# A change to a kernel

A Trainium2 kernel in Tile. Each change is traced through the code before it is run; then its result is given, and at the end why.

## The inputs

From the reference program:

~~~python
D_MODEL = 1024
BATCH = 1
SEQ = 256
DEPTH = 2
N_META = 16
MIX_WIDTH = 512
N_BRANCH = 3
N_Q_HEADS = 8
N_KV_HEADS = 2
HEAD_DIM = 64
Q_GROUP = N_Q_HEADS // N_KV_HEADS
WINDOW = 128
BLOCK = 128
ROPE_THETA = 10000.0
SSM_GROUP_SIZE = 16
SSM_GROUPS = MIX_WIDTH // SSM_GROUP_SIZE
SSM_STATE = 64
DT_MIN = 1e-3
DT_MAX = 1e-1
POOL_WINDOWS = (2, 4, 8, 16)
POOL_GROUP = MIX_WIDTH // len(POOL_WINDOWS)
D_FF = 4 * D_MODEL
EPS = 1e-6
NEG_INF = -1e30
Q_W = N_Q_HEADS * HEAD_DIM
KV_W = N_KV_HEADS * HEAD_DIM
OFF_Q = 0
OFF_K = OFF_Q + Q_W
OFF_V = OFF_K + KV_W
OFF_SSM = OFF_V + KV_W
OFF_POOL = OFF_SSM + MIX_WIDTH
OFF_GATE = OFF_POOL + MIX_WIDTH
D_IN = OFF_GATE + N_BRANCH * D_MODEL
kernel_name = "hybrid_gated_swa_s5_pool_encoder"
~~~

The reference program's inputs, by name, type and shape:

~~~text
x: float32 [1, 256, 1024]
meta_tokens: float32 [16, 1024]
norm_mix: float32 [2, 1024]
w_in: float32 [2, 1024, 4864]
attn_sink: float32 [2, 8]
ssm_lam_re: float32 [2, 2, 32, 64]
ssm_lam_im: float32 [2, 2, 32, 64]
ssm_log_dt: float32 [2, 2, 32]
ssm_b_re: float32 [2, 2, 32, 64, 16]
ssm_b_im: float32 [2, 2, 32, 64, 16]
ssm_c_re: float32 [2, 2, 32, 16, 64]
ssm_c_im: float32 [2, 2, 32, 16, 64]
ssm_d: float32 [2, 512]
ssm_glu_w: float32 [2, 512, 512]
ssm_glu_b: float32 [2, 512]
pool_w: float32 [2, 4, 128, 128]
pool_scale: float32 [2, 512]
w_branch: float32 [2, 3, 512, 1024]
w_out: float32 [2, 1024, 1024]
norm_mlp: float32 [2, 1024]
w_up: float32 [2, 1024, 4096]
w_down: float32 [2, 4096, 1024]
norm_final: float32 [1024]
~~~

## The kernel

This version passes the check below. Parts that the changes do not touch are left out, as marked.

~~~python
import math
from contextlib import ExitStack
import numpy as np
import concourse.bass as bass
import concourse.tile as tile
from concourse import mybir
from concourse._compat import with_exitstack
F32 = mybir.dt.float32
F32R = mybir.dt.float32r
I32 = mybir.dt.int32
AF = mybir.ActivationFunctionType
ALU = mybir.AluOpType
PSUM = bass.MemoryType.PSUM
DRAM = bass.MemoryType.DRAM
P = 128
D = 1024
KT = 8
NT = 272
NM = 16
DEPTH = 2
G = 32
LG = DEPTH * G
T = 4
C = NT // T
HC = C // 2
EPS = 1e-6
MAGIC = 12582912.0
# ... lines 28 to 33 left out
BOOST = 25.0
STEPS = 2
CAP = 2.0
FLAG = 12
LAGT = 5
# ... lines 39 to 42 left out
LAGP = 3
# ... lines 44 to 47 left out
SLAG = 1
ULAG = 3
WARM = 5
TB = 4
WINDOWS = (2, 4, 8, 16)
TWO_PI = 6.283185
C_ID, C_ONE, C_J, C_SW, C_EDGE, C_MASK, C_MMETA = 0, 128, 256, 291, 419, 483, 1027
C_W = 1299
B_B, B_C, B_M, B_COS, B_SIN, B_RHO = 0, 1024, 2304, 2560, 2840, 3120
B_W = 3392
def _r(ap):
    return ap.bitcast(F32R)
@with_exitstack
def encoder(ctx: ExitStack, tc: tile.TileContext, a: dict, out: bass.AP):
    nc = tc.nc
    V, S, PO, SY = nc.vector, nc.scalar, nc.gpsimd, nc.sync
# ... lines 64 to 66 left out
        def matmul(*args, **kw):
            i = nc.tensor.matmul(*args, **kw)
            return tc.keep_in_program_order(i) if late else i
        @staticmethod
        def transpose(*args, **kw):
            i = nc.tensor.transpose(*args, **kw)
            return tc.keep_in_program_order(i) if late else i
    cp = ctx.enter_context(tc.tile_pool(name="cp", bufs=1))
    wp = ctx.enter_context(tc.tile_pool(name="wp", bufs=1))
    sp = ctx.enter_context(tc.tile_pool(name="sp", bufs=1))
    pm = ctx.enter_context(tc.tile_pool(name="pm", bufs=1, space=PSUM))
    dp = ctx.enter_context(tc.tile_pool(name="dp", bufs=1, space=DRAM))
    h = cp.tile([P, KT, NT], F32, name="h")
    xh = cp.tile([P, KT, NT], F32, name="xh")
    xl = cp.tile([P, KT, NT], F32, name="xl")
    consts = cp.tile([P, C_W], F32, name="consts")
    vecs = cp.tile([P, 76], F32, name="vecs")
    ident = consts[:, C_ID : C_ID + P]
# ... lines 85 to 87 left out
    def gain(n, k):
        return vecs[:, n * KT + k : n * KT + k + 1]
    def glu_b(l, m):
        return vecs[:, 40 + 4 * l + m : 41 + 4 * l + m]
    def pscale(l, m):
        return vecs[:, 48 + 4 * l + m : 49 + 4 * l + m]
    def slots(i, name):
        return cp.tile([P, 8, NT], F32, tag=f"slots{i}", name=name, bufs=1)
    ys = {}
    def ybuf(b, t):
        return ys[b][:, t, :], ys[b][:, 4 + t, :]
    def mm_tile(name):
        return pm.tile([P, 512], F32, tag="mm", name=name, bufs=3)
    def aux_tile(name):
        return pm.tile([P, 512], F32, tag="aux", name=name, bufs=2)
    def tmp(name):
        return sp.tile([P, NT], F32, tag="tmp", name=name, bufs=TB)
    pin = tc.keep_in_program_order
    chunks = []
    made = {}
    def plan(ap, split=True):
        chunks.append((ap, split))
        return len(chunks) - 1
    AHEAD = 3
    WHOLE = {(0, 0), (0, 2)}
    def need(i, ahead=AHEAD, pinned=False):
        for j in range(len(made), min(i + ahead + 1, len(chunks))):
            ap, split = chunks[j]
            raw = wp.tile([P, 8, P], F32, tag="raw", name=f"raw{j}", bufs=3)
            SY.dma_start(raw[:, : ap.shape[1], :], ap)
            hi, lo = None, raw
            if split:
                hi = wp.tile([P, 8, P], F32, tag="hi", name=f"hi{j}", bufs=3)
                lo = wp.tile([P, 8, P], F32, tag="lo", name=f"lo{j}", bufs=3)
# ... lines 122 to 126 left out
        hi, lo = made[i]
        return [(hi[:, b, :] if hi is not None else None, lo[:, b, :]) for b in range(8)]
    def product(ps, ws, xs, start=True, stop=True):
        n = len(ws)
        for i, ((wh, wl), (xa, xb)) in enumerate(zip(ws, xs)):
            TE.matmul(ps, _r(wh), _r(xa), start=start and i == 0, stop=False)
            TE.matmul(ps, _r(wh), _r(xb), start=False, stop=False)
            TE.matmul(ps, _r(wl), _r(xa), start=False, stop=stop and i == n - 1)
    ORDER = ((0, 1, 2, 3), (2, 3, 0, 1))
# ... lines 136 to 163 left out
        def __init__(self, gen, rate, first=False):
            self.gen, self.rate, self.wait, self.credit = gen, rate, 0, 0.0
            side.insert(0 if first else len(side), self)
        def step(self):
            late.append(1)
            try:
                cost, self.wait = next(self.gen)
                self.credit -= cost
            except StopIteration:
                side.remove(self)
            late.pop()
        def run(self, rate):
            self.wait -= 1
            self.credit = min(self.credit + rate, max(rate, CAP))
            while self in side and self.wait <= 0 and self.credit > 0:
                self.step()
        def finish(self):
            while self in side:
                self.step()
    def pump(boost=0.0):
        for e in list(side):
            e.run(boost or e.rate)
    def first_pumps(after):
        with tc.issue_after(after):
            for _ in range(STEPS):
                pump()
    ssq = cp.tile([P, NT], F32, name="ssq")
    def squares(k, t0):
        hk = h[:, k, t0:]
        if k == 0:
            S.activation(ssq[:, t0:], hk, AF.Square)
        else:
            sq = tmp(f"sq{k}")
            S.activation(sq[:, t0:], hk, AF.Square)
            if k == KT - 1:
                return sq
            V.tensor_add(ssq[:, t0:], ssq[:, t0:], sq[:, t0:])
    def feed(n, k, t0):
        hk = h[:, k, t0:]
        S.activation(_r(xh[:, k, t0:]), hk, AF.Copy, scale=gain(n, k))
        V.scalar_tensor_tensor(
            _r(xl[:, k, t0:]), hk, gain(n, k), xh[:, k, t0:], ALU.mult, ALU.subtract
        )
        return squares(k, t0)
    eps = cp.tile([P, 1], F32, name="eps")
    PO.memset(eps, EPS)
    S.activation(ssq[:, 0:1], eps, AF.Abs_reciprocal_sqrt)
    def stats(name, t0, parts=None):
        parts = parts or [ssq]
        ps = aux_tile(f"ss_{name}")[:, t0:NT]
        for i, p_ in enumerate(parts):
            TE.matmul(ps, ones, p_[:, t0:], start=i == 0, stop=i == len(parts) - 1)
        y = sp.tile([P, NT], F32, tag="rstd", name=f"rstd_{name}", bufs=2)
        x, t = tmp(f"nx_{name}")[:, t0:], tmp(f"nt_{name}")[:, t0:]
        yy = y[:, t0:]
        S.activation(yy, ps, AF.Abs_reciprocal_sqrt, scale=1.0 / D, bias=eps)
# ... lines 220 to 227 left out
    par = {}
    space = []
    def st(n=1):
        k = next(k for k, (_, o) in enumerate(space) if o + n * G <= _.shape[1])
        t_, o = space[k]
        space[k] = (t_, o + n * G)
        t_ = t_[:, o : o + n * G]
        return t_ if n == 1 else t_.rearrange("p (n g) -> p n g", n=n)
    def exp_acc(x):
        k, r, p, k1, e = st(), st(), st(), st(), st()
        V.tensor_scalar(x, x, -170.0, 100.0, ALU.max, ALU.min)
        V.tensor_scalar(k, x, 1.4426950408889634, MAGIC, ALU.mult, ALU.add)
        V.tensor_scalar(k, k, -MAGIC, None, ALU.add)
        V.scalar_tensor_tensor(r, k, -0.693359375, x, ALU.mult, ALU.add)
        V.scalar_tensor_tensor(r, k, 2.12194440e-4, r, ALU.mult, ALU.add)
        V.tensor_scalar(p, r, 1.0 / 40320.0, None, ALU.mult)
        for d in (5040.0, 720.0, 120.0, 24.0, 6.0, 2.0, 1.0):
            V.scalar_tensor_tensor(p, p, 1.0 / d, r, ALU.add, ALU.mult)
        V.tensor_scalar(p, p, 1.0, None, ALU.add)
        V.tensor_scalar(k1, k, 0.5, MAGIC, ALU.mult, ALU.add)
        V.tensor_scalar(k1, k1, -MAGIC, None, ALU.add)
        V.tensor_tensor(k, k, k1, ALU.subtract)
        for q in (k1, k):
            V.tensor_scalar(q, q, 127.0, 8388608.0, ALU.add, ALU.mult)
            V.tensor_copy(e.bitcast(I32), q)
            V.tensor_tensor(p, p, e, ALU.mult)
        return p
    def twice(c, s, co, so, w):
        V.scalar_tensor_tensor(so, s, 2.0, c, ALU.mult, ALU.mult)
        V.scalar_tensor_tensor(w, s, -2.0, s, ALU.mult, ALU.mult)
        V.tensor_scalar(co, w, 1.0, None, ALU.add)
    lams = {}
    def params_load(l, eng):
        if l == 0:
            space[:] = [(slots(3, "scratch").rearrange("p s n -> p (s n)"), 0)]
        else:
            space[:] = [
                (sp.tile([P, 1024], F32, tag=f"b{i}", name=f"scratch{i}", bufs=1), 0) for i in (1, 2)
            ]
        lams[l] = st(3)
        eng.dma_start(lams[l], a["lam"][l])
    def ssm_params(l):
# ... lines 270 to 273 left out
        mt = st(4)
        if not par:
            par.update(
                f4=cp.tile([P, G], F32, name="f4"),
                f=cp.tile([P, 2, G], F32, name="f"),
                gt=cp.tile([P, 2, 4, G], F32, name="gt"),
                bz=cp.tile([P, 2, 4, 80], F32, name="bz"),
                ub=cp.tile([P, 2, 4, 2, C], F32, name="ub"),
                rhos=cp.tile([P, DEPTH, G], F32, name="rhos"),
            )
            PO.memset(par["bz"], 0.0)
            PO.memset(par["ub"], 0.0)
        f4, f, gt = par["f4"], par["f"], par["gt"]
        rho = par["rhos"][:, l]
        dt = exp_acc(lam[:, 2])
        yield 3.0, 0
# ... lines 290 to 294 left out
        V.tensor_tensor(mt[:, 1], mag, mag, ALU.mult)
        V.tensor_tensor(mt[:, 0], mt[:, 1], mag, ALU.mult)
        V.memset(mt[:, 3], 1.0)
        V.tensor_tensor(rho, mt[:, 1], mt[:, 1], ALU.mult)
        yield 3.0, 0
        k, z, s_, c_, w = st(), st(), st(), st(), st()
        V.tensor_scalar(k, th, 1.0 / (2 * math.pi), MAGIC, ALU.mult, ALU.add)
        V.tensor_scalar(k, k, -MAGIC, None, ALU.add)
# ... lines 303 to 308 left out
        V.tensor_tensor(f4, f4, k, ALU.subtract)
        V.tensor_scalar(th, th, 0.25, None, ALU.mult)
        V.tensor_tensor(z, th, th, ALU.mult)
        V.tensor_scalar(s_, z, 1.0 / 362880, None, ALU.mult)
        for d in (-1.0 / 5040, 1.0 / 120, -1.0 / 6):
            V.scalar_tensor_tensor(s_, s_, d, z, ALU.add, ALU.mult)
        V.scalar_tensor_tensor(s_, s_, 1.0, th, ALU.add, ALU.mult)
        V.tensor_scalar(c_, z, -1.0 / 3628800, None, ALU.mult)
        for d in (1.0 / 40320, -1.0 / 720, 1.0 / 24, -0.5):
            V.scalar_tensor_tensor(c_, c_, d, z, ALU.add, ALU.mult)
        V.tensor_scalar(c_, c_, 1.0, None, ALU.add)
        yield 3.0, 0
        ct, sn = st(4), st(4)
# ... lines 322 to 346 left out
        yield 2.0, 0
        ffd = dp.tile([P, 2, P], F32, name=f"ffd{l}")
        ff = st(8).rearrange("p (c s) g -> p c s g", c=2)
        for ri in range(2):
            u1, u2 = st(4), st(4)
            V.tensor_tensor(u1, ct, f[:, ri : ri + 1].to_broadcast([P, 4, G]), ALU.mult)
            V.tensor_tensor(u2, sn, f[:, 1 - ri : 2 - ri].to_broadcast([P, 4, G]), ALU.mult)
            V.tensor_tensor(u1, u1, u2, ALU.add if ri == 0 else ALU.subtract)
            for lo in (0, 64):
                for b in range(2):
                    o = ff[lo : lo + 64, ri].rearrange("p s (q b r) -> p s q b r", q=4, b=2)
# ... lines 358 to 364 left out
        ps = aux_tile(f"fft{l}")
        fs = temp(f"fs{l}")[:, : 2 * P]
        for ri in range(2):
# ... lines 368 to 371 left out
        S.dma_start(ffd.rearrange("p c n -> p (c n)"), fs)
        par["ffd", l] = ffd
        yield 0.2, 0
        for e in range(4):
            m_ = rho if e == 3 else mt[:, 2 - e]
            for ri, tr in ((0, ct), (1, sn)):
                V.tensor_tensor(gt[0:64, ri, e], m_[0:64], tr[0:64, e], ALU.mult)
                V.tensor_tensor(gt[64:, ri, 3 - e], m_[64:], tr[64:, e], ALU.mult)
        yield 1.5, 0
    def temp(name):
        return sp.tile([P, 2 * NT], F32, tag="te", name=name, bufs=3)
    prepared = {}
    def prepare(l, q, bun):
        g0 = 8 * q
        nm = f"{l}_{q}"
        fb = par["f"][:, :, g0 : g0 + 8]
        bz, gt = par["bz"], par["gt"]
        b1 = sp.tile([P, 1024], F32, tag="b1", name=f"b1{nm}", bufs=1)
        b2 = sp.tile([P, 1024], F32, tag="b2", name=f"b2{nm}", bufs=1)
        cc = sp.tile([P, 256], F32, tag="cc", name=f"cc{nm}", bufs=1)
        bc = sp.tile([P, 256], F32, tag="bc", name=f"bc{nm}", bufs=1)
        fd = par["ffd", l].rearrange("(s q b r) c n -> q b s (r c n)", s=T, q=4, b=2)
        SY.dma_start(cc, a["c_col"][l, q])
        SY.dma_start(bc, a["b_col"][l, q])
# ... lines 396 to 403 left out
        f4 = par["f4"][:, g0 : g0 + 8].unsqueeze(2).to_broadcast([P, 8, HC + 1])
# ... lines 405 to 408 left out
        S.activation(rr, ang, AF.Sin, scale=TWO_PI / 2)
        S.activation(rr, rr, AF.Square)
        S.activation(bun[:, B_COS : B_COS + 280], rr, AF.Copy, scale=-2.0, bias=1.0)
        rho = bun[:, B_RHO : B_RHO + 272].rearrange("p (g j) -> p g j", g=8)
        rh = par["rhos"][:, l, g0 : g0 + 8].unsqueeze(2).to_broadcast([P, 8, HC])
        S.activation(rho, rh, AF.Copy)
        PO.memset(rho[:, :, 0], 0.0)
        yield 1.0, 0
        cv = cc.rearrange("p (c g n) -> p c g n", c=2, g=8)
        cs = bun[:, B_C : B_C + 1280].rearrange("p (c g m) -> p c g m", c=2, g=8)
        cg = bun[:, B_C : B_C + 1280].rearrange("p (c g e n) -> p c g e n", c=2, g=8, e=5)
        S.activation(cg[:, 0, :, 0], cv[:, 0], AF.Copy)
        S.activation(cg[:, 1, :, 0], cv[:, 1], AF.Copy, scale=-1.0)
        ge = [
            gt[:, x, :, g0 : g0 + 8].rearrange("p e g -> p g e").unsqueeze(3).to_broadcast([P, 8, 4, 16])
            for x in range(2)
        ]
        ce = [cv[:, c].unsqueeze(2).to_broadcast([P, 8, 4, 16]) for c in range(2)]
        for c in range(2):
            te = temp(f"tc{nm}{c}")[:, :512]
            o = cg[:, c, :, 1:]
            V.tensor_tensor(o, ce[c], ge[0], ALU.mult)
            V.tensor_tensor(te.rearrange("p (g e n) -> p g e n", g=8, e=4), ce[1 - c], ge[1], ALU.mult)
            ow, tw = cs[:, c, :, 16:], te.rearrange("p (g m) -> p g m", g=8)
            if c == 0:
                V.tensor_tensor(ow, ow, tw, ALU.subtract)
            else:
                V.scalar_tensor_tensor(ow, ow, -1.0, tw, ALU.mult, ALU.subtract)
            yield 1.8, 0
        b1v, b2v = (x.rearrange("p (r c n) -> p r c n", r=4, c=2) for x in (b1, b2))
        bm = bun[:, B_B : B_B + 1024].rearrange("p (r c n) -> p r c n", r=4, c=2)
        bv = bc.rearrange("p (c g n) -> p c g n", c=2, g=8)
        td = dp.tile([16, 8, 7, 16], F32, name=f"td{nm}")
        for hb in range(2):
            gs = slice(4 * hb, 4 * hb + 4)
            te = temp(f"tq{nm}{hb}")
            t1v, t2v = (
                te[:, 128 * x : 128 * x + 128].rearrange("p (c g n) -> p c g n", c=2, g=4)
                for x in range(2)
            )
            for tv, x in ((t1v, 0), (t2v, 1)):
                fx = fb[:, x : x + 1, gs].unsqueeze(3).to_broadcast([P, 2, 4, 16])
                V.tensor_tensor(tv, bv[:, :, gs], fx, ALU.mult)
            V.tensor_tensor(bz[:, 0, :, 64:80], t1v[:, 0], t2v[:, 1], ALU.subtract)
            V.tensor_tensor(bz[:, 1, :, 64:80], t1v[:, 1], t2v[:, 0], ALU.add)
            S.activation(bz[0:64, :, :, 0:16], bz[0:64, :, :, 64:80], AF.Copy)
            S.activation(bz[64:, :, :, 32:48], bz[64:, :, :, 64:80], AF.Copy)
            tz = temp(f"tz{nm}{hb}")[0:16]
            dd = tz[:, 448:512].rearrange("p (g n) -> p g n", g=4)
            tz = tz[:, :448].rearrange("p (g e n) -> p g e n", g=4, e=7)
            V.tensor_tensor(
                dd,
                dvec[:, l * G + g0 + 4 * hb : l * G + g0 + 4 * hb + 4].unsqueeze(2).to_broadcast([16, 4, 16]),
                ident[0:16, 0:16].unsqueeze(1).to_broadcast([16, 4, 16]),
                ALU.mult,
            )
            c = hb
            te = temp(f"tm{nm}{c}")[:, :512]
            tv = te.rearrange("p (r n) -> p r n", r=4)
            o = bm[:, :, c]
# ... lines 469 to 474 left out
            for gl in range(4):
                for c in range(2):
# ... lines 477 to 479 left out
                    )
            S.activation(tz[:, :, 0:3], pv[32:48, :, 2:5], AF.Copy)
            S.activation(tz[:, :, 4:7], pv[0:16, :, 1:4], AF.Copy)
            V.tensor_tensor(tz[:, :, 3], pv[64:80, :, 0], dd, ALU.add)
            SY.dma_start(td[:, gs], tz)
            yield 0.2, 0
        mv = bun[:, B_M : B_M + 256].rearrange("(b q s) (r n) -> b s q r n", b=2, s=T, r=4)
        tw = td.rearrange("q (r b) e n -> b q r (e n)", b=2)
        for b in range(2):
# ... lines 489 to 492 left out
    def bundle(name):
        return sp.tile([P, B_W], F32, tag="bun", name=name, bufs=2)
    bund = dp.tile([2, P, B_W], F32, name="bund")
    dvec = cp.tile([16, LG], F32, name="dvec")
    SY.dma_start(dvec, a["d_vec"])
    PIECES = ((0, B_C), (B_C, B_M), (B_M, B_W))
    buns = {}
    def prep(l):
        yield from ssm_params(l)
        for q in range(4):
            while l == 0 and q >= 2 and q - 2 not in scanned:
                yield 0.0, 1
            bun = bundle(f"b{l}{q}")
            yield from prepare(l, q, bun)
            if l == 0 or q >= 2:
                buns[l, q] = bun
            else:
                for o, e in PIECES:
                    SY.dma_start(bund[q, :, o:e], bun[:, o:e])
    zt = cp.tile([P, 4, NT], F32, name="zt")
    udram = {}
    scanned = set()
    def scan_quarter(l, q):
        nm = f"{l}_{q}"
# ... lines 517 to 529 left out
        bm = bun[:, B_B : B_B + 1024].rearrange("p (r c n) -> p r c n", r=4, c=2)
        cs = bun[:, B_C : B_C + 1280].rearrange("p (c g m) -> p c g m", c=2, g=8)
        mv = bun[:, B_M : B_M + 256].rearrange("p (r n) -> p r n", r=4)
        cosv = bun[:, B_COS : B_COS + 280].rearrange("p (g j) -> p g j", g=8)
        sinv = bun[:, B_SIN : B_SIN + 280].rearrange("p (g j) -> p g j", g=8)
        rho = bun[:, B_RHO : B_RHO + 272]
        x = sp.tile([P, 1088], F32, tag="sx", name=f"x{nm}", bufs=1)
        z = sp.tile([P, 1096], F32, tag="sz", name=f"z{nm}", bufs=1)
        xv = x.rearrange("p (c s g j) -> p c s g j", c=2, s=2, g=8)
        zv = z.rearrange("p (c s m) -> p c s m", c=2, s=2)
        def tab(v, gs):
            n = gs.stop - gs.start
            return v[:, gs, :HC].unsqueeze(1).to_broadcast([P, 2, n, HC])
        for hb in range(2):
            ps = pm.tile([P, 2, 512], F32, tag="ll", name=f"l{nm}{hb}", bufs=1)
            for rl in range(2):
                r = 2 * hb + rl
                for c in range(2):
                    o = ps[:, c, rl * 2 * C : (rl + 1) * 2 * C].rearrange("p (b c) -> p b c", b=2)
                    TE.matmul(o[0:64], bm[:, r, c, 0:64], u[:, r], start=True, stop=True)
                    TE.matmul(o[64:], bm[:, r, c, 64:], u[:, r, :, ::-1], start=True, stop=True)
            gs = slice(4 * hb, 4 * hb + 4)
            lv = [ps[:, c, : 4 * C].rearrange("p (g s j) -> p s g j", g=4, s=2) for c in range(2)]
            for c in range(2):
                tv = temp(f"tl{nm}{hb}{c}")[:, : 4 * C].rearrange("p (s g j) -> p s g j", s=2, g=4)
                o = xv[:, c, :, gs]
                V.tensor_tensor(o, lv[c], tab(cosv, gs), ALU.mult)
                V.tensor_tensor(tv, lv[1 - c], tab(sinv, gs), ALU.mult)
                V.tensor_tensor(o, o, tv, ALU.subtract if c else ALU.add)
            yield 2.1, (LAGL0, LAGL1)[l] if hb == 0 else 0
        sm = sp.tile([P, 4, 16], F32, tag="sm", name=f"sm{nm}", bufs=1)
        ze, e1, e2, s34 = (sm[:, i].rearrange("p (c g) -> p c g", c=2) for i in range(4))
        n = 8 * HC
        for k in range(2):
            for c in range(2):
                V.tensor_tensor_scan(
                    zv[:, c, k, 2 : n + 2], rho, xv[:, c, k].rearrange("p g j -> p (g j)"),
                    0.0, ALU.mult, ALU.add,
                )
            heads = zv[:, :, k, 1 : 1 + n].rearrange("p c (g j) -> p c g j", g=8)[:, :, :, 0]
            if k == 0:
                V.tensor_copy(
                    ze, zv[:, :, 0, 2 : 2 + n].rearrange("p c (g j) -> p c g j", g=8)[:, :, :, HC - 1]
                )
                V.memset(heads, 0.0)
                c34 = cosv[:, :, HC].unsqueeze(1).to_broadcast([P, 2, 8])
                s34t = sinv[:, :, HC].unsqueeze(1).to_broadcast([P, 2, 8])
# ... lines 577 to 581 left out
                V.tensor_tensor(
                    e1, s34, par["rhos"][:, l, g0 : g0 + 8].unsqueeze(1).to_broadcast([P, 2, 8]), ALU.mult
                )
                xf = xv[:, :, 1, :, 0]
                V.tensor_tensor(xf, xf, e1, ALU.add)
                yield 1.6, 0
            else:
                V.tensor_copy(heads, s34)
                yield 0.8, 0
        sv = x.rearrange("p (c g s j) -> p c s g j", c=2, g=8, s=2)
        sg = x.rearrange("p (c g m) -> p c g m", c=2, g=8)
        st2 = sp.tile([P, 1088], F32, tag="st2", name=f"st2{nm}", bufs=1)
        so = st2.rearrange("p (c g m) -> p c g m", c=2, g=8)
        zc = [
            zv[:, c, :, 1 : 1 + n].rearrange("p s (g j) -> p s g j", g=8) for c in range(2)
        ]
        al = slice(0, 8)
        for c in range(2):
            tv = temp(f"tr{nm}{c}").rearrange("p (g s j) -> p s g j", g=8, s=2)
            V.tensor_tensor(sv[:, c], zc[c], tab(cosv, al), ALU.mult)
            V.tensor_tensor(tv, zc[1 - c], tab(sinv, al), ALU.mult)
            V.tensor_tensor(sv[:, c], sv[:, c], tv, ALU.add if c else ALU.subtract)
            S.activation(so[64:, c], sg[64:, c, :, ::-1], AF.Copy)
            S.activation(so[0:64, c], sg[0:64, c], AF.Copy)
            yield 1.9, c * (LAGY0, LAGY1)[l]
        ps = aux_tile(f"y{nm}")
# ... lines 608 to 615 left out
        yt = sp.tile([P, NT], F32, tag="yt", name=f"yt{nm}", bufs=1)
        S.activation(yt, ps[:, :NT], AF.Copy)
        yd = dp.tile([P, NT], F32, name=f"yd{nm}")
        SY.dma_start(yd, yt)
        yq = sp.tile([P, T, C], F32, tag="yq", name=f"yq{nm}", bufs=1)
# ... lines 621 to 628 left out
    def scans(l):
        scanned.clear()
        for q in ORDER[l]:
            yield from scan_quarter(l, q)
    def attention(l, kr, qr, vt, waits):
# ... lines 634 to 640 left out
        for gi, (q0, w, mk) in enumerate(groups):
            yps = pm.tile([P, 512], F32, tag="yps", name=f"yps{l}{gi}", bufs=1)
            n = 4 if w == P else 1
            hw = 2 * w
            for j in range(2):
                nm = f"{l}{gi}{j}"
                r_ = slice(64 * j, 64 * j + 64)
                sc = sp.tile([P, 4, 4], F32, tag="sc", name=f"sc{nm}", bufs=2)
# ... lines 649 to 654 left out
                for t in range(n):
# ... lines 656 to 664 left out
                    p_ = sp.tile([P, NT], F32, tag="pp", name=f"p{nm}{t}", bufs=4)
# ... lines 666 to 685 left out
                for i in range(4):
# ... lines 687 to 694 left out
                    if i < 3:
# ... lines 696 to 699 left out
                        pts = sp.tile([P, 512], F32, tag="pts", name=f"pts{nm}{i}", bufs=2)
# ... lines 701 to 710 left out
    def pooling(l, i, u, pw, t0):
        w = WINDOWS[i]
        cur, lo, hi = u, -8, NT + 8
        n_ = 0
        while (1 << n_) < w:
            d1, d2 = (1, 0) if n_ == 0 else (1 << (n_ - 1), 1 << (n_ - 1))
            nlo, nhi = lo + d1, hi - d2
            nx = sp.tile([P, NT + 16], F32, tag="pl", name=f"pl{l}{i}{n_}", bufs=2)
# ... lines 719 to 724 left out
        dl = tmp(f"dl{l}{i}")
        uc, sc_ = u[:, 8 : 8 + NT], cur[:, 8 : 8 + NT]
        V.scalar_tensor_tensor(dl, sc_, 1.0 / w, uc, ALU.mult, ALU.subtract)
        eg = consts[:, C_EDGE + 16 * i : C_EDGE + 16 * i + 16]
        for o, e0 in ((0, 0), (NT - 8, 8)):
            V.tensor_tensor(dl[:, o : o + 8], sc_[:, o : o + 8], eg[:, e0 : e0 + 8], ALU.mult)
            V.tensor_tensor(dl[:, o : o + 8], dl[:, o : o + 8], uc[:, o : o + 8], ALU.subtract)
        yield 0.6 + 0.35 * n_, LAGP
        ps = aux_tile(f"pps{l}{i}")[:, : NT - t0]
# ... lines 734 to 751 left out
        ps = aux_tile("warm_ps")
        for _ in range(WARM):
# ... lines 754 to 766 left out
    def first(k):
        xn = tmp(f"xn{k}")
        pin(V.tensor_tensor(xn, h[:, k], rstd, ALU.mult))
        S.activation(_r(xh[:, k]), xn, AF.Copy, scale=gain(0, k))
        return xn
    def second(k, xn):
        pin(V.scalar_tensor_tensor(_r(xl[:, k]), xn, gain(0, k), xh[:, k], ALU.mult, ALU.subtract))
# ... lines 774 to 783 left out
    for l in range(DEPTH):
        t0 = 0 if l == 0 else NM
        N = NT - t0
# ... lines 787 to 790 left out
        def scaled(o, ps):
            if rstd is None:
                S.activation(o, ps, AF.Copy)
            else:
                r = rstd[:, NT - ps.shape[1] :] if len(ps.shape) == 2 else rstd.rearrange(
                    "p (c s) -> p s c", s=T)
                V.tensor_tensor(o, ps, r, ALU.mult)
        def proj(i, full=True, name=""):
            ps = mm_tile(f"pj{name}{l}")
            n = NT if full else N
            ws, x_ = need(i), xs if full else xc
            product(ps[:, :n], ws[:4], x_[:4], stop=False)
            pump()
            product(ps[:, :n], ws[4:], x_[4:], start=False)
            return ps[:, :n]
        def evac_u(q, ps):
            ue = tmp(f"ue{l}{q}").rearrange("p (s c) -> p s c", s=T)
            scaled(ue[:, ::-1], ps.rearrange("p (c s) -> p s c", s=T))
            ud = dp.tile([P, NT], F32, name=f"ud{l}{q}")
            S.dma_start(ud, ue.rearrange("p s c -> p (s c)"))
            udram[l, q] = ud
# ... lines 812 to 835 left out
        def rope(ps, o, c0, name):
            n = NT - c0
            xe = tmp(f"xe{name}")[:, :n]
            S.activation(xe, ps, AF.Copy)
            V.tensor_tensor(o[:, c0:], ps, crs[:, c0:], ALU.mult)
            yield 0.4, 1
            p2 = aux_tile(f"sw{name}")[:, :n]
            TE.matmul(p2, swap, xe, start=True, stop=True)
            tb = tmp(f"tb{name}")[:, :n]
            V.tensor_tensor(tb, p2, srs[:, c0:], ALU.mult)
            V.tensor_tensor(o[:, c0:], o[:, c0:], tb, ALU.add)
            yield 0.7, 0
        vt = sp.tile([P, 3, P], F32, tag="vt", name=f"vt{l}", bufs=1)
        def values(ps):
            scaled(ve, ps)
            yield 0.1, 1
            vp = aux_tile(f"vp{l}")
            for i, (k0, kn) in enumerate(((0, P), (P, P), (2 * P, NM))):
                TE.transpose(vp[:kn, i * P : (i + 1) * P], ve[:, k0 : k0 + kn], ident)
            S.activation(vt[:, 0:2].rearrange("p i n -> p (i n)"), vp[:, : 2 * P], AF.Copy)
            S.activation(vt[:NM, 2], vp[:NM, 2 * P : 3 * P], AF.Copy)
            yield 0.1, 0
# ... lines 858 to 861 left out
        def urgent(gen):
            e = Side(gen, 5.0, True)
            waits.append(e)
            e.step()
            e.wait += 1
            return e
# ... lines 868 to 878 left out
        for i in range(4):
            ps = proj(plans[l, "in"][10 + i], name=f"p{i}")
            pw = pw or need(plans[l, "pool"])
            u = sp.tile([P, NT + 16], F32, tag="pu", name=f"pu{l}{i}", bufs=2)
# ... lines 883 to 889 left out
        def gate(b, m):
            ps = proj(plans[l, "g", b][m], full=False, name=f"g{b}{m}")
            g = gates[:, m, t0:]
            if rstd is None:
                S.activation(g, ps, AF.Tanh, scale=0.5)
            else:
                V.tensor_tensor(g, ps, rstd[:, t0:], ALU.mult)
                S.activation(g, g, AF.Tanh, scale=0.5)
            pump()
# ... lines 899 to 935 left out
        for m2 in range(2):
            gw = need(plans[l, "glu"][m2])
            for i in range(2):
# ... lines 939 to 943 left out
                hb = sp.tile([P, 1], F32, tag="hb", name=f"hb{l}{m}", bufs=2)
# ... lines 945 to 971 left out
        rq = sp.tile([P, NT], F32, tag="rq", name=f"rq{l}", bufs=1)
# ... lines 973 to 1049 left out
def _pack(w):
    k, m = w.shape
    return w.reshape(k // P, P, m // P, P).transpose(2, 1, 0, 3)
def _layout(i):
    f = {k: np.asarray(v) for k, v in i.items()}
    L = DEPTH
# ... lines 1056 to 1058 left out
    heads = np.concatenate([np.r_[64 * t : 64 * t + 64, 64 * (t + 4) : 64 * (t + 4) + 64] for t in range(4)])
# ... lines 1060 to 1064 left out
    g0 = 1792
# ... lines 1066 to 1072 left out
        per = []
# ... lines 1074 to 1097 left out
    b = np.stack([f["ssm_b_re"], f["ssm_b_im"]])
    b = b.reshape(2, L, 2, 4, 4, 2, 64, 16)
    o["b_row"] = b.transpose(1, 3, 5, 7, 4, 0, 2, 6).reshape(L, 4, 2, 16, 1024)
    bc = b.reshape(2, L, 2, 4, 8, 64, 16)
    o["b_col"] = bc.transpose(1, 3, 2, 5, 0, 4, 6).reshape(L, 4, P, 256)
    c = np.stack([f["ssm_c_re"], f["ssm_c_im"]]).reshape(2, L, 2, 4, 8, 16, 64)
    o["c_col"] = c.transpose(1, 3, 2, 6, 0, 4, 5).reshape(L, 4, P, 256)
    o["d_vec"] = f["ssm_d"].reshape(L, G, 16).transpose(2, 0, 1).reshape(16, LG)
    return {k: np.ascontiguousarray(x, dtype=x.dtype) for k, x in o.items()}
def build(arrays):
    import concourse.bacc as _bacc
    nc = _bacc.Bacc("TRN2", target_bir_lowering=False, num_devices=1)
    args = {}
    for name, x in arrays.items():
        args[name] = nc.dram_tensor(
            f"in_{name}_dram", x.shape, mybir.dt.from_np(x.dtype), kind="ExternalInput"
        ).ap()
    out = nc.dram_tensor("out_0_dram", (P, KT, NT - NM), F32, kind="ExternalOutput").ap()
    with tile.TileContext(nc) as tc:
        encoder(tc, args, out)
    return nc
def kernel(**inputs):
    from concourse.bass_utils import run_bass_kernel_spmd as _run
    arrays = _layout(inputs)
    nc = build(arrays)
    r = _run(nc, [{f"in_{k}_dram": x for k, x in arrays.items()}], core_ids=[0])
    got = r.results[0]["out_0_dram"]
    return np.ascontiguousarray(got.transpose(2, 1, 0).reshape(1, NT - NM, D))
~~~

## The check

Each version is built for the chip and then run in the instruction-level simulator with its race detector on. The run must end, and the outputs must be finite and agree with the reference within bounds. A version can fail by a data race, a semaphore race, a deadlock, NaN or inf, wrong values, a read of memory that it has not written, or a refusal by the build. The simulator fills memory that was never written with NaN and refuses most reads of bytes that still belong to an earlier tile. Tile gives a tile its slot at its first write; tiles of one tag take their slots in the order in which the code first writes them, while other ready work may be reordered; a deadlock over slots is found when the kernel is built.

## Change 1, to the kernel above

~~~diff
--- before.py
+++ after.py
@@ -51,6 +51,10 @@
 TB = 4
 WINDOWS = (2, 4, 8, 16)
 TWO_PI = 6.283185
+EXP_C = (0.0013814601844534258, 0.008368715218959944, 0.04166838788830009, 0.1666652064534539,
+         0.4999999344869878, 1.0)
+SIN_C = (-0.00019517298882327887, 0.008332178145231697, -0.16666654943681816)
+COS_C = (2.4438451419793905e-05, -0.0013887367514012659, 0.04166664686640138, -0.5)
 C_ID, C_ONE, C_J, C_SW, C_EDGE, C_MASK, C_MMETA = 0, 128, 256, 291, 419, 483, 1027
 C_W = 1299
 B_B, B_C, B_M, B_COS, B_SIN, B_RHO = 0, 1024, 2304, 2560, 2840, 3120
@@ -240,9 +244,9 @@
         V.tensor_scalar(k, k, -MAGIC, None, ALU.add)
         V.scalar_tensor_tensor(r, k, -0.693359375, x, ALU.mult, ALU.add)
         V.scalar_tensor_tensor(r, k, 2.12194440e-4, r, ALU.mult, ALU.add)
-        V.tensor_scalar(p, r, 1.0 / 40320.0, None, ALU.mult)
-        for d in (5040.0, 720.0, 120.0, 24.0, 6.0, 2.0, 1.0):
-            V.scalar_tensor_tensor(p, p, 1.0 / d, r, ALU.add, ALU.mult)
+        V.tensor_scalar(p, r, EXP_C[0], None, ALU.mult)
+        for c in EXP_C[1:]:
+            V.scalar_tensor_tensor(p, p, c, r, ALU.add, ALU.mult)
         V.tensor_scalar(p, p, 1.0, None, ALU.add)
         V.tensor_scalar(k1, k, 0.5, MAGIC, ALU.mult, ALU.add)
         V.tensor_scalar(k1, k1, -MAGIC, None, ALU.add)
@@ -271,19 +275,21 @@
             params_load(l, SY)
         lam = lams[l]
         lr, li = lam[:, 0], lam[:, 1]
-        mt = st(4)
+        m5 = st(5)
+        mt = m5[:, 1:]
         if not par:
             par.update(
                 f4=cp.tile([P, G], F32, name="f4"),
                 f=cp.tile([P, 2, G], F32, name="f"),
-                gt=cp.tile([P, 2, 4, G], F32, name="gt"),
+                f2=cp.tile([P, 2, 8, 2, 4], F32, name="f2"),
+                gt=cp.tile([P, 2, 4, 4, 2, 8], F32, name="gt"),
                 bz=cp.tile([P, 2, 4, 80], F32, name="bz"),
                 ub=cp.tile([P, 2, 4, 2, C], F32, name="ub"),
                 rhos=cp.tile([P, DEPTH, G], F32, name="rhos"),
             )
             PO.memset(par["bz"], 0.0)
             PO.memset(par["ub"], 0.0)
-        f4, f, gt = par["f4"], par["f"], par["gt"]
+        f4, f, f2, gt = par["f4"], par["f"], par["f2"], par["gt"]
         rho = par["rhos"][:, l]
         dt = exp_acc(lam[:, 2])
         yield 3.0, 0
@@ -295,7 +301,8 @@
         V.tensor_tensor(mt[:, 1], mag, mag, ALU.mult)
         V.tensor_tensor(mt[:, 0], mt[:, 1], mag, ALU.mult)
         V.memset(mt[:, 3], 1.0)
-        V.tensor_tensor(rho, mt[:, 1], mt[:, 1], ALU.mult)
+        V.tensor_tensor(m5[:, 0], mt[:, 1], mt[:, 1], ALU.mult)
+        S.activation(rho, m5[:, 0], AF.Copy)
         yield 3.0, 0
         k, z, s_, c_, w = st(), st(), st(), st(), st()
         V.tensor_scalar(k, th, 1.0 / (2 * math.pi), MAGIC, ALU.mult, ALU.add)
@@ -309,12 +316,12 @@
         V.tensor_tensor(f4, f4, k, ALU.subtract)
         V.tensor_scalar(th, th, 0.25, None, ALU.mult)
         V.tensor_tensor(z, th, th, ALU.mult)
-        V.tensor_scalar(s_, z, 1.0 / 362880, None, ALU.mult)
-        for d in (-1.0 / 5040, 1.0 / 120, -1.0 / 6):
+        V.tensor_scalar(s_, z, SIN_C[0], None, ALU.mult)
+        for d in SIN_C[1:]:
             V.scalar_tensor_tensor(s_, s_, d, z, ALU.add, ALU.mult)
         V.scalar_tensor_tensor(s_, s_, 1.0, th, ALU.add, ALU.mult)
-        V.tensor_scalar(c_, z, -1.0 / 3628800, None, ALU.mult)
-        for d in (1.0 / 40320, -1.0 / 720, 1.0 / 24, -0.5):
+        V.tensor_scalar(c_, z, COS_C[0], None, ALU.mult)
+        for d in COS_C[1:]:
             V.scalar_tensor_tensor(c_, c_, d, z, ALU.add, ALU.mult)
         V.tensor_scalar(c_, c_, 1.0, None, ALU.add)
         yield 3.0, 0
@@ -344,14 +351,19 @@
             V.tensor_tensor(w, p1, li, ALU.mult)
             V.tensor_tensor(f[:, o], f[:, o], w, op)
             V.tensor_tensor(f[:, o], f[:, o], den, ALU.mult)
+        for x, c, sg in ((0, 0, 1.0), (0, 1, 1.0), (1, 0, 1.0), (1, 1, -1.0)):
+            S.activation(f2[:, x, :, c], f[:, x].rearrange("p (i g) -> p i g", i=8), AF.Copy, scale=sg)
         yield 2.0, 0
         ffd = dp.tile([P, 2, P], F32, name=f"ffd{l}")
         ff = st(8).rearrange("p (c s) g -> p c s g", c=2)
+        us = [st(8).rearrange("p (c s) g -> p c s g", c=2) for _ in range(2)]
+        for x, tr, fx in ((us[0], ct, f), (us[1], sn, f[:, ::-1])):
+            V.tensor_tensor(
+                x, tr.unsqueeze(1).to_broadcast([P, 2, 4, G]), fx.unsqueeze(2).to_broadcast([P, 2, 4, G]), ALU.mult
+            )
         for ri in range(2):
-            u1, u2 = st(4), st(4)
-            V.tensor_tensor(u1, ct, f[:, ri : ri + 1].to_broadcast([P, 4, G]), ALU.mult)
-            V.tensor_tensor(u2, sn, f[:, 1 - ri : 2 - ri].to_broadcast([P, 4, G]), ALU.mult)
-            V.tensor_tensor(u1, u1, u2, ALU.add if ri == 0 else ALU.subtract)
+            u1 = us[0][:, ri]
+            V.tensor_tensor(u1, u1, us[1][:, ri], ALU.add if ri == 0 else ALU.subtract)
             for lo in (0, 64):
                 for b in range(2):
                     o = ff[lo : lo + 64, ri].rearrange("p s (q b r) -> p s q b r", q=4, b=2)
@@ -372,23 +384,25 @@
         S.dma_start(ffd.rearrange("p c n -> p (c n)"), fs)
         par["ffd", l] = ffd
         yield 0.2, 0
-        for e in range(4):
-            m_ = rho if e == 3 else mt[:, 2 - e]
+        for lo in (0, 64):
+            r_ = slice(lo, lo + 64)
             for ri, tr in ((0, ct), (1, sn)):
-                V.tensor_tensor(gt[0:64, ri, e], m_[0:64], tr[0:64, e], ALU.mult)
-                V.tensor_tensor(gt[64:, ri, 3 - e], m_[64:], tr[64:, e], ALU.mult)
-        yield 1.5, 0
+                o = gt[r_, ri] if lo == 0 else gt[r_, ri, ::-1]
+                i0, i1 = (x[r_].rearrange("p e (q g) -> p e q g", q=4) for x in (m5[:, 3::-1], tr))
+                V.tensor_tensor(o[:, :, :, 0], i0, i1, ALU.mult)
+        for ri, sg in ((0, -1.0), (1, 1.0)):
+            S.activation(gt[:, ri, :, :, 1], gt[:, ri, :, :, 0], AF.Copy, scale=sg)
+        yield 1.0, 0
     def temp(name):
         return sp.tile([P, 2 * NT], F32, tag="te", name=name, bufs=3)
     prepared = {}
     def prepare(l, q, bun):
         g0 = 8 * q
         nm = f"{l}_{q}"
-        fb = par["f"][:, :, g0 : g0 + 8]
-        bz, gt = par["bz"], par["gt"]
+        f2, bz, gt = par["f2"], par["bz"], par["gt"]
         b1 = sp.tile([P, 1024], F32, tag="b1", name=f"b1{nm}", bufs=1)
         b2 = sp.tile([P, 1024], F32, tag="b2", name=f"b2{nm}", bufs=1)
-        cc = sp.tile([P, 256], F32, tag="cc", name=f"cc{nm}", bufs=1)
+        cc = sp.tile([P, 384], F32, tag="cc", name=f"cc{nm}", bufs=1)
         bc = sp.tile([P, 256], F32, tag="bc", name=f"bc{nm}", bufs=1)
         fd = par["ffd", l].rearrange("(s q b r) c n -> q b s (r c n)", s=T, q=4, b=2)
         SY.dma_start(cc, a["c_col"][l, q])
@@ -414,54 +428,46 @@
         S.activation(rho, rh, AF.Copy)
         PO.memset(rho[:, :, 0], 0.0)
         yield 1.0, 0
-        cv = cc.rearrange("p (c g n) -> p c g n", c=2, g=8)
+        cv = cc.rearrange("p (x n) -> p x n", n=16)
         cs = bun[:, B_C : B_C + 1280].rearrange("p (c g m) -> p c g m", c=2, g=8)
-        cg = bun[:, B_C : B_C + 1280].rearrange("p (c g e n) -> p c g e n", c=2, g=8, e=5)
-        S.activation(cg[:, 0, :, 0], cv[:, 0], AF.Copy)
-        S.activation(cg[:, 1, :, 0], cv[:, 1], AF.Copy, scale=-1.0)
+        cg = bun[:, B_C : B_C + 1280].rearrange("p (x e n) -> p x e n", x=16, e=5)
+        S.activation(cg[:, 0:8, 0], cv[:, 0:8], AF.Copy)
+        S.activation(cg[:, 8:, 0], cv[:, 8:16], AF.Copy, scale=-1.0)
         ge = [
-            gt[:, x, :, g0 : g0 + 8].rearrange("p e g -> p g e").unsqueeze(3).to_broadcast([P, 8, 4, 16])
+            gt[:, x, :, q].rearrange("p e c g -> p (c g) e").unsqueeze(3).to_broadcast([P, 16, 4, 16])
             for x in range(2)
         ]
-        ce = [cv[:, c].unsqueeze(2).to_broadcast([P, 8, 4, 16]) for c in range(2)]
-        for c in range(2):
-            te = temp(f"tc{nm}{c}")[:, :512]
-            o = cg[:, c, :, 1:]
-            V.tensor_tensor(o, ce[c], ge[0], ALU.mult)
-            V.tensor_tensor(te.rearrange("p (g e n) -> p g e n", g=8, e=4), ce[1 - c], ge[1], ALU.mult)
-            ow, tw = cs[:, c, :, 16:], te.rearrange("p (g m) -> p g m", g=8)
-            if c == 0:
-                V.tensor_tensor(ow, ow, tw, ALU.subtract)
-            else:
-                V.scalar_tensor_tensor(ow, ow, -1.0, tw, ALU.mult, ALU.subtract)
-            yield 1.8, 0
+        ce = [cv[:, 8 * x : 8 * x + 16].unsqueeze(2).to_broadcast([P, 16, 4, 16]) for x in range(2)]
+        te = bun[:, B_B : B_B + 1024].rearrange("p (x e n) -> p x e n", x=16, e=4)
+        o = cg[:, :, 1:]
+        V.tensor_tensor(o, ce[0], ge[0], ALU.mult)
+        yield 1.2, 0
+        V.tensor_tensor(te, ce[1], ge[1], ALU.mult)
+        V.tensor_tensor(o, o, te, ALU.subtract)
+        yield 2.4, 0
         b1v, b2v = (x.rearrange("p (r c n) -> p r c n", r=4, c=2) for x in (b1, b2))
         bm = bun[:, B_B : B_B + 1024].rearrange("p (r c n) -> p r c n", r=4, c=2)
-        bv = bc.rearrange("p (c g n) -> p c g n", c=2, g=8)
+        bv = bc.rearrange("p (h x n) -> p h x n", h=2, x=8)
+        dd = sp.tile([16, 8, 16], F32, tag="dd", name=f"dd{nm}", bufs=1)
+        V.tensor_tensor(
+            dd, dvec[:, l * G + g0 : l * G + g0 + 8].unsqueeze(2).to_broadcast([16, 8, 16]),
+            ident[0:16, 0:16].unsqueeze(1).to_broadcast([16, 8, 16]), ALU.mult,
+        )
         td = dp.tile([16, 8, 7, 16], F32, name=f"td{nm}")
         for hb in range(2):
             gs = slice(4 * hb, 4 * hb + 4)
-            te = temp(f"tq{nm}{hb}")
-            t1v, t2v = (
-                te[:, 128 * x : 128 * x + 128].rearrange("p (c g n) -> p c g n", c=2, g=4)
-                for x in range(2)
+            tq = temp(f"tq{nm}{hb}")[:, :256]
+            V.tensor_tensor(
+                tq.rearrange("p (x y n) -> p x y n", x=2, y=8),
+                bv[:, hb].unsqueeze(1).to_broadcast([P, 2, 8, 16]),
+                f2[:, :, 2 * q + hb].rearrange("p x c g -> p x (c g)").unsqueeze(3).to_broadcast([P, 2, 8, 16]),
+                ALU.mult,
             )
-            for tv, x in ((t1v, 0), (t2v, 1)):
-                fx = fb[:, x : x + 1, gs].unsqueeze(3).to_broadcast([P, 2, 4, 16])
-                V.tensor_tensor(tv, bv[:, :, gs], fx, ALU.mult)
-            V.tensor_tensor(bz[:, 0, :, 64:80], t1v[:, 0], t2v[:, 1], ALU.subtract)
-            V.tensor_tensor(bz[:, 1, :, 64:80], t1v[:, 1], t2v[:, 0], ALU.add)
+            tv = tq.rearrange("p (x c g n) -> p x c g n", x=2, c=2, g=4)
+            V.tensor_tensor(bz[:, :, :, 64:80], tv[:, 0], tv[:, 1, ::-1], ALU.add)
             S.activation(bz[0:64, :, :, 0:16], bz[0:64, :, :, 64:80], AF.Copy)
             S.activation(bz[64:, :, :, 32:48], bz[64:, :, :, 64:80], AF.Copy)
-            tz = temp(f"tz{nm}{hb}")[0:16]
-            dd = tz[:, 448:512].rearrange("p (g n) -> p g n", g=4)
-            tz = tz[:, :448].rearrange("p (g e n) -> p g e n", g=4, e=7)
-            V.tensor_tensor(
-                dd,
-                dvec[:, l * G + g0 + 4 * hb : l * G + g0 + 4 * hb + 4].unsqueeze(2).to_broadcast([16, 4, 16]),
-                ident[0:16, 0:16].unsqueeze(1).to_broadcast([16, 4, 16]),
-                ALU.mult,
-            )
+            tz = temp(f"tz{nm}{hb}")[0:16, :448].rearrange("p (g e n) -> p g e n", g=4, e=7)
             c = hb
             te = temp(f"tm{nm}{c}")[:, :512]
             tv = te.rearrange("p (r n) -> p r n", r=4)
@@ -480,7 +486,7 @@
                     )
             S.activation(tz[:, :, 0:3], pv[32:48, :, 2:5], AF.Copy)
             S.activation(tz[:, :, 4:7], pv[0:16, :, 1:4], AF.Copy)
-            V.tensor_tensor(tz[:, :, 3], pv[64:80, :, 0], dd, ALU.add)
+            V.tensor_tensor(tz[:, :, 3], pv[64:80, :, 0], dd[:, gs], ALU.add)
             SY.dma_start(td[:, gs], tz)
             yield 0.2, 0
         mv = bun[:, B_M : B_M + 256].rearrange("(b q s) (r n) -> b s q r n", b=2, s=T, r=4)
@@ -535,41 +541,45 @@
         rho = bun[:, B_RHO : B_RHO + 272]
         x = sp.tile([P, 1088], F32, tag="sx", name=f"x{nm}", bufs=1)
         z = sp.tile([P, 1096], F32, tag="sz", name=f"z{nm}", bufs=1)
-        xv = x.rearrange("p (c s g j) -> p c s g j", c=2, s=2, g=8)
-        zv = z.rearrange("p (c s m) -> p c s m", c=2, s=2)
-        def tab(v, gs):
+        xv = x.rearrange("p (t g j) -> p t g j", t=4, g=8)
+        zv = z.rearrange("p (t m) -> p t m", t=4)
+        runs = (slice(0, 4, 3), slice(1, 3))
+        def tab(v, gs, t):
             n = gs.stop - gs.start
-            return v[:, gs, :HC].unsqueeze(1).to_broadcast([P, 2, n, HC])
+            return v[:, gs, :HC].unsqueeze(1).to_broadcast([P, t, n, HC])
         for hb in range(2):
-            ps = pm.tile([P, 2, 512], F32, tag="ll", name=f"l{nm}{hb}", bufs=1)
+            ps = pm.tile([P, 1024], F32, tag="ll", name=f"l{nm}{hb}", bufs=1)[:, 240:784]
             for rl in range(2):
                 r = 2 * hb + rl
+                us = u[:, r].rearrange("p b (s j) -> p b s j", s=2)
                 for c in range(2):
-                    o = ps[:, c, rl * 2 * C : (rl + 1) * 2 * C].rearrange("p (b c) -> p b c", b=2)
-                    TE.matmul(o[0:64], bm[:, r, c, 0:64], u[:, r], start=True, stop=True)
-                    TE.matmul(o[64:], bm[:, r, c, 64:], u[:, r, :, ::-1], start=True, stop=True)
+                    o = ps[:, 4 * C * rl : 4 * C * (rl + 1)].rearrange("p (b c m) -> p b c m", b=2, c=2)[:, :, c]
+                    fw, bw = (us[:, :, ::-1], us[:, :, :, ::-1]) if c else (u[:, r], u[:, r, :, ::-1])
+                    TE.matmul(o[0:64], bm[:, r, c, 0:64], fw, start=True, stop=True)
+                    TE.matmul(o[64:], bm[:, r, c, 64:], bw, start=True, stop=True)
             gs = slice(4 * hb, 4 * hb + 4)
-            lv = [ps[:, c, : 4 * C].rearrange("p (g s j) -> p s g j", g=4, s=2) for c in range(2)]
-            for c in range(2):
-                tv = temp(f"tl{nm}{hb}{c}")[:, : 4 * C].rearrange("p (s g j) -> p s g j", s=2, g=4)
-                o = xv[:, c, :, gs]
-                V.tensor_tensor(o, lv[c], tab(cosv, gs), ALU.mult)
-                V.tensor_tensor(tv, lv[1 - c], tab(sinv, gs), ALU.mult)
-                V.tensor_tensor(o, o, tv, ALU.subtract if c else ALU.add)
+            lv = ps.rearrange("p (g t j) -> p t g j", g=4, t=4)
+            o = xv[:, :, gs]
+            tv = temp(f"tl{nm}{hb}").rearrange("p (t g j) -> p t g j", t=4, g=4)
+            V.tensor_tensor(o, lv, tab(cosv, gs, 4), ALU.mult)
+            V.tensor_tensor(tv, lv[:, ::-1], tab(sinv, gs, 4), ALU.mult)
+            V.tensor_tensor(o[:, 0:2], o[:, 0:2], tv[:, 0:2], ALU.add)
+            V.tensor_tensor(o[:, 2:4], o[:, 2:4], tv[:, 2:4], ALU.subtract)
             yield 2.1, (LAGL0, LAGL1)[l] if hb == 0 else 0
         sm = sp.tile([P, 4, 16], F32, tag="sm", name=f"sm{nm}", bufs=1)
         ze, e1, e2, s34 = (sm[:, i].rearrange("p (c g) -> p c g", c=2) for i in range(4))
         n = 8 * HC
         for k in range(2):
-            for c in range(2):
+            zk = zv[:, runs[k]]
+            for t in range(4)[runs[k]]:
                 V.tensor_tensor_scan(
-                    zv[:, c, k, 2 : n + 2], rho, xv[:, c, k].rearrange("p g j -> p (g j)"),
+                    zv[:, t, 2 : n + 2], rho, xv[:, t].rearrange("p g j -> p (g j)"),
                     0.0, ALU.mult, ALU.add,
                 )
-            heads = zv[:, :, k, 1 : 1 + n].rearrange("p c (g j) -> p c g j", g=8)[:, :, :, 0]
+            heads = zk[:, :, 1 : 1 + n].rearrange("p c (g j) -> p c g j", g=8)[:, :, :, 0]
             if k == 0:
                 V.tensor_copy(
-                    ze, zv[:, :, 0, 2 : 2 + n].rearrange("p c (g j) -> p c g j", g=8)[:, :, :, HC - 1]
+                    ze, zk[:, :, 2 : 2 + n].rearrange("p c (g j) -> p c g j", g=8)[:, :, :, HC - 1]
                 )
                 V.memset(heads, 0.0)
                 c34 = cosv[:, :, HC].unsqueeze(1).to_broadcast([P, 2, 8])
@@ -582,7 +592,7 @@
                 V.tensor_tensor(
                     e1, s34, par["rhos"][:, l, g0 : g0 + 8].unsqueeze(1).to_broadcast([P, 2, 8]), ALU.mult
                 )
-                xf = xv[:, :, 1, :, 0]
+                xf = xv[:, runs[1], :, 0]
                 V.tensor_tensor(xf, xf, e1, ALU.add)
                 yield 1.6, 0
             else:
@@ -593,13 +603,13 @@
         st2 = sp.tile([P, 1088], F32, tag="st2", name=f"st2{nm}", bufs=1)
         so = st2.rearrange("p (c g m) -> p c g m", c=2, g=8)
         zc = [
-            zv[:, c, :, 1 : 1 + n].rearrange("p s (g j) -> p s g j", g=8) for c in range(2)
+            zv[:, t, 1 : 1 + n].rearrange("p s (g j) -> p s g j", g=8) for t in (slice(0, 2), slice(3, 1, -1))
         ]
         al = slice(0, 8)
         for c in range(2):
             tv = temp(f"tr{nm}{c}").rearrange("p (g s j) -> p s g j", g=8, s=2)
-            V.tensor_tensor(sv[:, c], zc[c], tab(cosv, al), ALU.mult)
-            V.tensor_tensor(tv, zc[1 - c], tab(sinv, al), ALU.mult)
+            V.tensor_tensor(sv[:, c], zc[c], tab(cosv, al, 2), ALU.mult)
+            V.tensor_tensor(tv, zc[1 - c], tab(sinv, al, 2), ALU.mult)
             V.tensor_tensor(sv[:, c], sv[:, c], tv, ALU.add if c else ALU.subtract)
             S.activation(so[64:, c], sg[64:, c, :, ::-1], AF.Copy)
             S.activation(so[0:64, c], sg[0:64, c], AF.Copy)
@@ -726,9 +736,9 @@
         uc, sc_ = u[:, 8 : 8 + NT], cur[:, 8 : 8 + NT]
         V.scalar_tensor_tensor(dl, sc_, 1.0 / w, uc, ALU.mult, ALU.subtract)
         eg = consts[:, C_EDGE + 16 * i : C_EDGE + 16 * i + 16]
-        for o, e0 in ((0, 0), (NT - 8, 8)):
-            V.tensor_tensor(dl[:, o : o + 8], sc_[:, o : o + 8], eg[:, e0 : e0 + 8], ALU.mult)
-            V.tensor_tensor(dl[:, o : o + 8], dl[:, o : o + 8], uc[:, o : o + 8], ALU.subtract)
+        de, se, ue = (x.rearrange("p (a e) -> p a e", e=8)[:, :: NT // 8 - 1] for x in (dl, sc_, uc))
+        V.tensor_tensor(de, se, eg.rearrange("p (a e) -> p a e", e=8), ALU.mult)
+        V.tensor_tensor(de, de, ue, ALU.subtract)
         yield 0.6 + 0.35 * n_, LAGP
         ps = aux_tile(f"pps{l}{i}")[:, : NT - t0]
         TE.matmul(ps, pw[i][1], dl[:, t0:], start=True, stop=True)
@@ -1098,10 +1108,11 @@
     b = np.stack([f["ssm_b_re"], f["ssm_b_im"]])
     b = b.reshape(2, L, 2, 4, 4, 2, 64, 16)
     o["b_row"] = b.transpose(1, 3, 5, 7, 4, 0, 2, 6).reshape(L, 4, 2, 16, 1024)
-    bc = b.reshape(2, L, 2, 4, 8, 64, 16)
-    o["b_col"] = bc.transpose(1, 3, 2, 5, 0, 4, 6).reshape(L, 4, P, 256)
-    c = np.stack([f["ssm_c_re"], f["ssm_c_im"]]).reshape(2, L, 2, 4, 8, 16, 64)
-    o["c_col"] = c.transpose(1, 3, 2, 6, 0, 4, 5).reshape(L, 4, P, 256)
+    bc = b.reshape(2, L, 2, 4, 2, 4, 64, 16)
+    o["b_col"] = bc.transpose(1, 3, 2, 6, 4, 0, 5, 7).reshape(L, 4, P, 256)
+    c = np.stack([f["ssm_c_re"], f["ssm_c_im"], f["ssm_c_re"]])
+    c = c.reshape(3, L, 2, 4, 8, 16, 64)
+    o["c_col"] = c.transpose(1, 3, 2, 6, 0, 4, 5).reshape(L, 4, P, 384)
     o["d_vec"] = f["ssm_d"].reshape(L, G, 16).transpose(2, 0, 1).reshape(16, LG)
     return {k: np.ascontiguousarray(x, dtype=x.dtype) for k, x in o.items()}
 def build(arrays):
~~~

### Trace

1. The hunks, in order.
 - New tuples `EXP_C`, `SIN_C`, `COS_C`, used in `exp_acc` and in the sine and cosine polynomials.
 - `ssm_params`: `m5 = st(5)`, with `mt` as its tail. New `cp` tile `f2`; `gt` becomes [P,2,4,4,2,8]; `rho` is copied by ScalarE.
 - `f2` is filled; `us` replaces `u1`/`u2`; `gt` is written in a new loop.
 - `prepare`: `cc` is 384 wide, `te` lies in `bun`'s `B_B` part, `dd` is its own tag, and `bv`/`tq` have a new order.
 - `scan_quarter`: the "ll" tile is flat and cut at 240:784, with four runs `t` in `xv`/`zv`.
 - `pooling`: each operation now covers both edges.
 - `_layout`: `b_col` is reordered and `c_col` holds re, im, re.

2. Polynomials. `EXP_C` runs p = r·c0, then five (p+c)·r steps ending with 1.0, then +1. That is 1 + r + 0.49999993r² + 0.16666521r³ + 0.041668r⁴ + 0.00837r⁵ + 0.00138r⁶, close to exp for |r| ≤ 0.35. Sine has coefficients −0.16667, 0.00833, −0.000195, then (s+1)·th. Cosine has −0.5, 0.041667, −0.001389, 0.0000244, then +1. Signs and parity match the old series. The range reduction of `th` is partly left out; the multiplication by 0.25 suits such fits.

3. Scratch space. Does `st` run out? For l=0 there are 2176/32 = 68 places; for l=1, two tiles of 32 places. `m5` adds one place. `us` takes 2×8 = 16, the same as the old 2×(4+4). In larger pieces, `ff` and `us` need 24 places. With l=1, the first tile takes 3+5+5+5+5 = 23 before `ct` and `sn`, plus the left-out takes, so the second tile has room for 24 unless the left-out lines take many places. No printed line makes it overflow. SBUF growth is f2 512 + gt 1024 + cc 512 + dd 512 = 2560 B; the whole total cannot be formed because other tiles are left out.

4. `gt`. `m5[:, 3::-1]` gives m5[3], m5[2], m5[1], m5[0] = mt[2], mt[1], mt[0], rho: the old order for e = 0..3. For partitions 64 and up, `gt[r_, ri, ::-1]` puts e in 3−e, as before. Each operand is [64,4,4,8], and both inputs start in the same quadrant. m5[:,0] is written by the preceding `V.tensor_tensor`. Then component c=1 is a ScalarE copy with −1 for ri=0 and +1 for ri=1. Every `gt` element is therefore written before `prepare`, whose generator follows `ssm_params`.

5. C factors. `cv` is [P,24,16] with re, im, re; `ce[0]` is rows 0–15 (re, im) and `ce[1]` rows 8–23 (im, re). `ge[x]` merges c (stride 8) and g (stride 1) legally into 16. For c=0: re·g0 − im·g1. For c=1: im·(−g0) − re·g1. The old code made −(im·g0) − re·g1, so they agree. `c_col` transposes to L, q, direction, 64, 3, 8, 16, giving 128 rows by 384. `cg` has 16·5·16 = 1280 columns, correct.

6. Is `te` in `bun[:, 0:1024]` clobbered or read stale? It is written and read by consecutive VectorE operations, over columns 0–1023, while `cg` holds 1024–2303. `bm` is taken for writing later, in the hb loop. Tile tracks both orders within one tile, so the scratch use precedes the real contents.

7. B factors. `f2[:, x, :, c]` takes f split as 8 × 4; index 2q+hb covers groups 8q+4hb to +3. Only x=1, c=1 is negated. `tv[:,0] + tv[:,1,::-1]` gives c=0: b0·f0 − b1·f1; c=1: b1·f0 + b0·f1. Both are the old results. `b_col` becomes L, q, direction, 64, h, c, g, 16, so `bv[:, hb]` is (c g) by 16. Every operand has at most three free dimensions.

8. `dd` and the te ring. `dd` [16,8,16] is written once and read as `dd[:, gs]`, [16,4,16], in both halves. With one buffer, the next `prepare` waits only for these reads, which were issued earlier. `tz` now gets its slot later, at its ScalarE copies; its three written ranges 0–2, 3 and 4–6 cover all seven entries before the DMA. `tq`, `tm` and `tz` fit three slots and none waits on a later tile.

9. `us` in `ssm_params`. us[0] = ct·f[c] and us[1] = sn·f[1−c]. ri=0 adds, ri=1 subtracts: same as before. The name `u1` remains bound for the left-out lines.

10. PSUM. 4·C = 272, so rl=0 writes tile columns 240–511 and rl=1 writes 512–783. Each matmul stays in one bank: the largest rl=0 view ends at 68+136+68 = 272, meaning column 512 exclusive. The Trainium skill's PSUM page says a start matmul clears bits over the bank, not data; each of these is a complete group, so earlier results survive. The combined VectorE read spans two banks after the matmuls, and has only one PSUM input.

11. Is the run order consistent? For c=1, `fw` swaps the two halves. `bw` reverses all 68 columns and then swaps halves, which equals reversing j inside each half: `us[:, :, :, ::-1]`. So t = (c0,s0), (c0,s1), (c1,s1), (c1,s0). `lv[:, ::-1]` pairs t=0 with 3 and 1 with 2, the same s. Moving [.,2,2,34] and output [.,2,68] both have 136 elements; whether the builder compares dimension counts is not shown.

12. Scans. runs[0] gives t 0 and 3 (s=0); runs[1] gives t 1 and 2 (s=1), both in c order. z has 1096/4 = 274 columns, and the scan writes 2–273. `heads` takes column 1 and each group's boundary after `ze` is copied. `zc[1]` uses slice(3,1,−1), t=3 then 2: s0, s1. The last zc read, 1–272, is all written. `tab` calls in print carry the new argument.

13. Pooling. 272 = 34·8; step 33 takes blocks 0 and 33, columns 0–7 and 264–271. `eg` splits to 2×8. The values equal the old pair.

14. Weighing. No fault was found. The riskiest new accesses are the flat PSUM tile with swapped c=1 halves, closed by the 240 offset placing the boundary at column 512 and by `fw`/`bw`, and the bigger scratch pieces, whose left-out share remains a small doubt, as does the matmul's shape check. The forecast is a pass.

Verdict before the run: it passes the check (chance of passing: 86 in 100).

### Result

The version passed the check.

## Why change 1 passed

A near version was refused by the build:

~~~text
AssertionError: scalar_tensor_tensor: out lowers to [[512, 64], [-64, 4], [16, 4], [1, 8]], which has 3 free dimensions of more than one element; the compiler back end takes at most two besides the partition dimension (contiguous dimensions merge: slice or rearrange the operand so that they do, or issue one scalar_tensor_tensor per outer index) (the compiler back end: "ScalarTensorTensor instruction requires 2D or 3D inputs")
  line 183, in run: self.step()
  line 174, in step: cost, self.wait = next(self.gen)
  line 508, in prep: yield from ssm_params(l)
  line 392, in ssm_params: V.scalar_tensor_tensor(o[:, :, :, 0], i0, sg, i1, ALU.mult, ALU.mult)
~~~

From that version to this one (the hunks that bear on the fault; 3 others are left out):

~~~diff
--- before.py
+++ after.py
@@ -387,8 +387,8 @@
         for lo in (0, 64):
             r_ = slice(lo, lo + 64)
-            for ri, tr, sg in ((0, ct, 1.0), (1, sn, -1.0)):
+            for ri, tr in ((0, ct), (1, sn)):
                 o = gt[r_, ri] if lo == 0 else gt[r_, ri, ::-1]
                 i0, i1 = (x[r_].rearrange("p e (q g) -> p e q g", q=4) for x in (m5[:, 3::-1], tr))
-                V.scalar_tensor_tensor(o[:, :, :, 0], i0, sg, i1, ALU.mult, ALU.mult)
+                V.tensor_tensor(o[:, :, :, 0], i0, i1, ALU.mult)
         for ri, sg in ((0, -1.0), (1, 1.0)):
             S.activation(gt[:, ri, :, :, 1], gt[:, ri, :, :, 0], AF.Copy, scale=sg)
@@ -444,11 +444,10 @@
         yield 1.2, 0
         V.tensor_tensor(te, ce[1], ge[1], ALU.mult)
-        V.tensor_tensor(o, o, te, ALU.add)
+        V.tensor_tensor(o, o, te, ALU.subtract)
         yield 2.4, 0
         b1v, b2v = (x.rearrange("p (r c n) -> p r c n", r=4, c=2) for x in (b1, b2))
         bm = bun[:, B_B : B_B + 1024].rearrange("p (r c n) -> p r c n", r=4, c=2)
         bv = bc.rearrange("p (h x n) -> p h x n", h=2, x=8)
-        tzq = sp.tile([16, 8, 8, 16], F32, tag="tz", name=f"tz{nm}", bufs=1)
-        dd = tzq[:, :, 7]
+        dd = sp.tile([16, 8, 16], F32, tag="dd", name=f"dd{nm}", bufs=1)
         V.tensor_tensor(
             dd, dvec[:, l * G + g0 : l * G + g0 + 8].unsqueeze(2).to_broadcast([16, 8, 16]),
~~~

The easiest place to break is the `gt` fill and its sign. For `lo == 0` the output strides 64, 16, 1 over counts 4, 4, 8 let e and q merge, leaving two free dimensions. For `lo == 64`, `gt[r_, ri, ::-1]` gives e a step of -64, nothing merges, and three remain: `[-64, 4], [16, 4], [1, 8]`, the pattern in the near version's message. By that message, `scalar_tensor_tensor` takes at most two free dimensions; the rule is the message's.

Here `V.tensor_tensor(o[:, :, :, 0], i0, i1, ALU.mult)` writes the same pattern; the build accepted it. `tensor_tensor` has no immediate, so the -1.0 that the near version put on `sn` had to go elsewhere: `V.tensor_tensor(o, o, te, ALU.subtract)` in `prepare` replaces its add. With the ScalarE copies giving c=1 scale -1.0 for ri=0 and 1.0 for ri=1, the results are re·g0 − im·g1 and −im·g0 − re·g1, the values of the kernel before the change.

That kernel also used `scalar_tensor_tensor` for the sign, but on `ow, tw`, views of 8 groups by 64 columns: two free dimensions.

On a chip. No chip run of this version is shown, and a pass in the simulator leaves that open.

The trace in hindsight. The forecast was right. Steps 4 and 5 decided it: they follow the `gt` order and both signs through to `subtract`. Step 4 gives each operand as [64,4,4,8] but never merges strides or counts dimensions against the instruction's limit, so the refusal one edit away went unseen. The result settles step 3's scratch doubt and step 11's open question about the matmul's dimension counts: the build took both, and the values agreed. Step 3's 23 includes a second set of five places from an `exp_acc` call not printed, a guess; step 2's sine and cosine range rests partly on left-out lines.

To carry over. When a write is given a reversed or interleaved view, merge its strides and count the free dimensions left for each instruction, `scalar_tensor_tensor` taking two by the message; when a sign then leaves that instruction, follow it to the add or subtract that carries it.
